# Moving the weight low-part subtraction for qkv and early attention-output slots from GpSimd to the vector engine

A Trainium2 kernel in raw Bass, reviewed for correctness before it was run.

## The reference

~~~python
import math
import jax, jax.numpy as jnp
from jax import lax
import numpy as np
D_MODEL = 1024
BATCH = 1
SEQ = 512
DEPTH = 2
DEC_BATCH = 8
DEC_SEQ = 16
PAST_LEN = 512
CHUNK = 64
N_AB = (DEPTH + 1) // 2
N_ATT = DEPTH // 2
D_A = D_MODEL // 2
HEAD_A = 64
H_A = D_A // HEAD_A
DECAY_LORA = 64
AAA_LORA = 64
GATE_LORA = 128
A_COLS = 3 * D_A + DECAY_LORA + AAA_LORA + GATE_LORA
LNX_EPS = 64e-5
D_B = D_MODEL - D_A
GROUP_CH = 16
N_GROUPS = D_B // GROUP_CH
P_STATE = 64
AB_COLS = A_COLS + D_B
HEAD_DIM = 64
N_HEADS = D_MODEL // HEAD_DIM
N_KV = 4
GQ = N_HEADS // N_KV
WINDOW = 128
WIN_CHUNKS = WINDOW // CHUNK
WIN_BUF = min(WINDOW, PAST_LEN)
QKV_COLS = (N_HEADS + 2 * N_KV) * HEAD_DIM
SCALE = HEAD_DIM ** -0.5
D_FF = 4 * D_MODEL
RMS_EPS = 1e-6
kernel_name = 'hybrid_rwkv7_s5_swa_stream_step'
def rms_norm(x, g):
    xf = x.astype(jnp.float32)
    y = xf * lax.rsqrt(jnp.mean(xf * xf, axis=-1, keepdims=True) + RMS_EPS)
    return (y * g.astype(jnp.float32)).astype(x.dtype)
def rwkv7_mix(za, shift_prev, s0, p):
    bsz, t, _ = za.shape
    f32 = jnp.float32
    z_prev = jnp.concatenate([shift_prev[:, None].astype(za.dtype), za[:, :-1]], axis=1)
    zs = za + p['mu'] * (z_prev - za)
    cuts = [D_A, 2 * D_A, 3 * D_A, 3 * D_A + DECAY_LORA, 3 * D_A + DECAY_LORA + AAA_LORA]
    r, k, v, wl, al, gl = jnp.split(zs, cuts, axis=-1)
    w = -jax.nn.softplus(-(p['w0'] + jnp.tanh(wl) @ p['w2']).astype(f32)) - 0.5
    decay = jnp.exp(-jnp.exp(w))
    a = jax.nn.sigmoid((p['a0'] + al @ p['a2']).astype(f32))
    g = (jax.nn.sigmoid(gl) @ p['g2']).astype(f32)
    def heads(u):
        return u.astype(f32).reshape(bsz, t, H_A, HEAD_A)
    r, k, v, decay, a = heads(r), heads(k), heads(v), heads(decay), heads(a)
    kk = k * p['k_k'].astype(f32).reshape(H_A, HEAD_A)
    kk = kk / jnp.maximum(jnp.sqrt(jnp.sum(kk * kk, axis=-1, keepdims=True)), 1e-12)
    k = k * (1.0 + (a - 1.0) * p['k_a'].astype(f32).reshape(H_A, HEAD_A))
    b_vec = kk * a
    def step(S, inp):
        r_t, w_t, k_t, v_t, kk_t, b_t = inp
        sa = jnp.einsum('bhvk,bhk->bhv', S, -kk_t)
        S = S * w_t[:, :, None, :] + sa[..., None] * b_t[:, :, None, :] + v_t[..., None] * k_t[:, :, None, :]
        return S, jnp.einsum('bhvk,bhk->bhv', S, r_t)
    xs = tuple(jnp.moveaxis(u, 1, 0) for u in (r, decay, k, v, kk, b_vec))
    s_final, o = lax.scan(step, s0.astype(f32), xs)
    o = jnp.moveaxis(o, 0, 1)
    mu = jnp.mean(o, axis=-1, keepdims=True)
    var = jnp.mean(jnp.square(o - mu), axis=-1, keepdims=True)
    o = ((o - mu) * lax.rsqrt(var + LNX_EPS)).reshape(bsz, t, D_A) * p['lnx_w'] + p['lnx_b']
    bonus = jnp.sum(r * k * p['r_k'].astype(f32), axis=-1, keepdims=True) * v
    o = (o + bonus.reshape(bsz, t, D_A)) * g
    return o.astype(za.dtype), za[:, -1], s_final
def s5_mix(u, h0_re, h0_im, p):
    bsz, t, _ = u.shape
    f32 = jnp.float32
    lam = lax.complex(jnp.minimum(p['lam_re'].astype(f32), -1e-4), p['lam_im'].astype(f32))
    dt = jnp.exp(p['log_dt'].astype(f32))[:, None]
    lam_dt = lam * dt
    lam_bar = jnp.exp(lam_dt)
    b = lax.complex(p['b_re'].astype(f32), p['b_im'].astype(f32))
    b_bar = ((lam_bar - 1.0) / lam)[..., None] * b
    uf = u.astype(f32)
    bu = jnp.einsum('gpc,btgc->btgp', b_bar, uf.reshape(bsz, t, N_GROUPS, GROUP_CH))
    cnt = jnp.ones((1, t, 1, 1), f32)
    def combine(e1, e2):
        n1, b1 = e1
        n2, b2 = e2
        return n1 + n2, jnp.exp(n2 * lam_dt) * b1 + b2
    _, h = lax.associative_scan(combine, (cnt, bu), axis=1)
    if h0_re is not None:
        h0 = lax.complex(h0_re.astype(f32), h0_im.astype(f32))
        pos = jnp.arange(1, t + 1, dtype=f32)[None, :, None, None]
        h = h + jnp.exp(pos * lam_dt) * h0[:, None]
    c = lax.complex(p['c_re'].astype(f32), p['c_im'].astype(f32))
    y = jnp.real(jnp.einsum('gcp,btgp->btgc', c, h)).reshape(bsz, t, D_B) + p['d'].astype(f32) * uf
    y = jax.nn.gelu(y)
    y = y * jax.nn.sigmoid(y @ p['w_glu'].astype(f32))
    h_last = h[:, -1]
    return y.astype(u.dtype), jnp.real(h_last), jnp.imag(h_last)
def ab_layer(x, g_norm, p, shift_prev, s_rwkv, h_re, h_im):
    z = rms_norm(x, g_norm) @ p['w_in']
    oa, shift_new, s_new = rwkv7_mix(z[..., :A_COLS], shift_prev, s_rwkv, p)
    ob, hr, hi = s5_mix(z[..., A_COLS:], h_re, h_im, p)
    y = x + jnp.concatenate([oa, ob], axis=-1) @ p['w_out']
    return y, s_new, shift_new, hr, hi
def qkv_heads(x, g_norm, p):
    bsz, t, _ = x.shape
    qkv = rms_norm(x, g_norm) @ p['w_qkv']
    q, k, v = jnp.split(qkv, [N_HEADS * HEAD_DIM, (N_HEADS + N_KV) * HEAD_DIM], axis=-1)
    q = rms_norm(q.reshape(bsz, t, N_KV, GQ, HEAD_DIM), p['q_norm'])
    k = rms_norm(k.reshape(bsz, t, N_KV, HEAD_DIM), p['k_norm'])
    return q, k, v.reshape(bsz, t, N_KV, HEAD_DIM)
def sink_softmax(s, valid, sink):
    s = jnp.where(valid, s, -jnp.inf)
    m = jnp.maximum(jnp.max(s, axis=-1, keepdims=True), sink)
    e = jnp.exp(s - m)
    return e / (jnp.sum(e, axis=-1, keepdims=True) + jnp.exp(sink - m))
def band_chunks(u):
    nc = u.shape[1]
    up = jnp.concatenate([jnp.zeros_like(u[:, :WIN_CHUNKS - 1]), u], axis=1)
    return jnp.concatenate([up[:, j:j + nc] for j in range(WIN_CHUNKS)], axis=2)
def attn_prompt(x, g_norm, p):
    bsz, t, _ = x.shape
    nc = t // CHUNK
    f32 = jnp.float32
    q, k, v = qkv_heads(x, g_norm, p)
    qc = q.reshape(bsz, nc, CHUNK, N_KV, GQ, HEAD_DIM).astype(f32)
    kb = band_chunks(k.reshape(bsz, nc, CHUNK, N_KV, HEAD_DIM)).astype(f32)
    vb = band_chunks(v.reshape(bsz, nc, CHUNK, N_KV, HEAD_DIM)).astype(f32)
    s = jnp.einsum('bnqkgd,bnskd->bnkgqs', qc, kb) * SCALE
    key_chunk = jnp.arange(nc)[:, None] - (WIN_CHUNKS - 1) + (jnp.arange(WIN_CHUNKS * CHUNK) // CHUNK)[None, :]
    valid = (key_chunk >= 0)[None, :, None, None, None, :]
    sink = p['sinks'].astype(f32).reshape(N_KV, GQ)[:, :, None, None]
    pr = sink_softmax(s, valid, sink)
    o = jnp.einsum('bnkgqs,bnskd->bnqkgd', pr, vb).reshape(bsz, t, N_HEADS * HEAD_DIM)
    y = x + o.astype(x.dtype) @ p['w_out']
    return y, k[:, t - WIN_BUF:], v[:, t - WIN_BUF:]
def attn_sample(x, g_norm, p, ck, cv):
    bsz, t, _ = x.shape
    f32 = jnp.float32
    q, k, v = qkv_heads(x, g_norm, p)
    kf = jnp.concatenate([ck.astype(k.dtype), k], axis=1)
    vf = jnp.concatenate([cv.astype(v.dtype), v], axis=1)
    qpos = PAST_LEN + jnp.arange(t)
    kpos = PAST_LEN - WIN_BUF + jnp.arange(WIN_BUF + t)
    diff = qpos[:, None] // CHUNK - kpos[None, :] // CHUNK
    valid = (diff >= 0) & (diff < WIN_CHUNKS) & (kpos[None, :] >= 0)
    s = jnp.einsum('bqkgd,bskd->bkgqs', q.astype(f32), kf.astype(f32)) * SCALE
    sink = p['sinks'].astype(f32).reshape(N_KV, GQ)[:, :, None, None]
    pr = sink_softmax(s, valid, sink)
    o = jnp.einsum('bkgqs,bskd->bqkgd', pr, vf.astype(f32)).reshape(bsz, t, N_HEADS * HEAD_DIM)
    y = x + o.astype(x.dtype) @ p['w_out']
    return y, kf[:, t:], vf[:, t:]
def ffn(x, g_norm, w1, w2):
    h = jnp.square(jax.nn.relu(rms_norm(x, g_norm) @ w1))
    return x + h @ w2
def setup_inputs(seed: int = 0) -> dict:
    key = jax.random.key(seed)
    ks = iter(jax.random.split(key, 48))
    def nrm(shape, scale):
        return scale * jax.random.normal(next(ks), shape, jnp.float32)
    def uni(shape, lo, hi):
        return jax.random.uniform(next(ks), shape, jnp.float32, lo, hi)
    n_idx = jnp.arange(P_STATE, dtype=jnp.float32)[None, None, :]
    return {
        'x_prompt': nrm((BATCH, SEQ, D_MODEL), 1.0),
        'x_sample': nrm((DEC_BATCH, DEC_SEQ, D_MODEL), 1.0),
        'state_rwkv': nrm((N_AB, DEC_BATCH, H_A, HEAD_A, HEAD_A), 0.5),
        'state_shift': nrm((N_AB, DEC_BATCH, A_COLS), 1.0),
        'state_ssm_re': nrm((N_AB, DEC_BATCH, N_GROUPS, P_STATE), 0.1),
        'state_ssm_im': nrm((N_AB, DEC_BATCH, N_GROUPS, P_STATE), 0.1),
        'cache_k': nrm((N_ATT, DEC_BATCH, WIN_BUF, N_KV, HEAD_DIM), 1.0),
        'cache_v': nrm((N_ATT, DEC_BATCH, WIN_BUF, N_KV, HEAD_DIM), 1.0),
        'norm_mix': 1.0 + nrm((DEPTH, D_MODEL), 0.02),
        'norm_ffn': 1.0 + nrm((DEPTH, D_MODEL), 0.02),
        'ab_w_in': nrm((N_AB, D_MODEL, AB_COLS), D_MODEL ** -0.5),
        'ab_mu': uni((N_AB, A_COLS), 0.0, 1.0),
        'rwkv_w0': uni((N_AB, D_A), -6.0, 0.0),
        'rwkv_w2': nrm((N_AB, DECAY_LORA, D_A), 0.1 * DECAY_LORA ** -0.5),
        'rwkv_a0': nrm((N_AB, D_A), 0.1),
        'rwkv_a2': nrm((N_AB, AAA_LORA, D_A), 0.1 * AAA_LORA ** -0.5),
        'rwkv_g2': nrm((N_AB, GATE_LORA, D_A), GATE_LORA ** -0.5),
        'rwkv_k_k': 0.85 + nrm((N_AB, D_A), 0.02),
        'rwkv_k_a': 1.0 + nrm((N_AB, D_A), 0.02),
        'rwkv_r_k': nrm((N_AB, H_A, HEAD_A), 0.1),
        'rwkv_lnx_w': 1.0 + nrm((N_AB, D_A), 0.02),
        'rwkv_lnx_b': nrm((N_AB, D_A), 0.02),
        's5_lam_re': -0.5 + nrm((N_AB, N_GROUPS, P_STATE), 0.01),
        's5_lam_im': math.pi * n_idx + nrm((N_AB, N_GROUPS, P_STATE), 0.01),
        's5_log_dt': uni((N_AB, N_GROUPS), math.log(1e-3), math.log(1e-1)),
        's5_b_re': nrm((N_AB, N_GROUPS, P_STATE, GROUP_CH), (2 * GROUP_CH) ** -0.5),
        's5_b_im': nrm((N_AB, N_GROUPS, P_STATE, GROUP_CH), (2 * GROUP_CH) ** -0.5),
        's5_c_re': nrm((N_AB, N_GROUPS, GROUP_CH, P_STATE), (2 * P_STATE) ** -0.5),
        's5_c_im': nrm((N_AB, N_GROUPS, GROUP_CH, P_STATE), (2 * P_STATE) ** -0.5),
        's5_d': nrm((N_AB, D_B), 1.0),
        's5_w_glu': nrm((N_AB, D_B, D_B), D_B ** -0.5),
        'ab_w_out': nrm((N_AB, D_A + D_B, D_MODEL), (D_A + D_B) ** -0.5),
        'att_w_qkv': nrm((N_ATT, D_MODEL, QKV_COLS), D_MODEL ** -0.5),
        'att_q_norm': 1.0 + nrm((N_ATT, HEAD_DIM), 0.02),
        'att_k_norm': 1.0 + nrm((N_ATT, HEAD_DIM), 0.02),
        'att_sinks': nrm((N_ATT, N_HEADS), 0.5),
        'att_w_out': nrm((N_ATT, N_HEADS * HEAD_DIM, D_MODEL), (N_HEADS * HEAD_DIM) ** -0.5),
        'ffn_w1': nrm((DEPTH, D_MODEL, D_FF), D_MODEL ** -0.5),
        'ffn_w2': nrm((DEPTH, D_FF, D_MODEL), D_FF ** -0.5),
    }
def reference(x_prompt, x_sample, state_rwkv, state_shift, state_ssm_re, state_ssm_im, cache_k, cache_v,
              norm_mix, norm_ffn, ab_w_in, ab_mu, rwkv_w0, rwkv_w2, rwkv_a0, rwkv_a2, rwkv_g2,
              rwkv_k_k, rwkv_k_a, rwkv_r_k, rwkv_lnx_w, rwkv_lnx_b,
              s5_lam_re, s5_lam_im, s5_log_dt, s5_b_re, s5_b_im, s5_c_re, s5_c_im, s5_d, s5_w_glu,
              ab_w_out, att_w_qkv, att_q_norm, att_k_norm, att_sinks, att_w_out, ffn_w1, ffn_w2):
    xp, xs = x_prompt, x_sample
    bp = xp.shape[0]
    p_rwkv, p_shift, p_re, p_im, p_k, p_v = [], [], [], [], [], []
    s_rwkv, s_shift, s_re, s_im, s_k, s_v = [], [], [], [], [], []
    for layer in range(DEPTH):
        i = layer // 2
        if layer % 2 == 0:
            pab = dict(w_in=ab_w_in[i], w_out=ab_w_out[i], mu=ab_mu[i], w0=rwkv_w0[i], w2=rwkv_w2[i],
                       a0=rwkv_a0[i], a2=rwkv_a2[i], g2=rwkv_g2[i], k_k=rwkv_k_k[i], k_a=rwkv_k_a[i],
                       r_k=rwkv_r_k[i], lnx_w=rwkv_lnx_w[i], lnx_b=rwkv_lnx_b[i],
                       lam_re=s5_lam_re[i], lam_im=s5_lam_im[i], log_dt=s5_log_dt[i],
                       b_re=s5_b_re[i], b_im=s5_b_im[i], c_re=s5_c_re[i], c_im=s5_c_im[i],
                       d=s5_d[i], w_glu=s5_w_glu[i])
            zero_shift = jnp.zeros((bp, A_COLS), xp.dtype)
            zero_rwkv = jnp.zeros((bp, H_A, HEAD_A, HEAD_A), jnp.float32)
            xp, st, sh, hr, hi = ab_layer(xp, norm_mix[layer], pab, zero_shift, zero_rwkv, None, None)
            p_rwkv.append(st); p_shift.append(sh); p_re.append(hr); p_im.append(hi)
            xs, st, sh, hr, hi = ab_layer(xs, norm_mix[layer], pab, state_shift[i], state_rwkv[i],
                                          state_ssm_re[i], state_ssm_im[i])
            s_rwkv.append(st); s_shift.append(sh); s_re.append(hr); s_im.append(hi)
        else:
            pat = dict(w_qkv=att_w_qkv[i], q_norm=att_q_norm[i], k_norm=att_k_norm[i],
                       sinks=att_sinks[i], w_out=att_w_out[i])
            xp, kn, vn = attn_prompt(xp, norm_mix[layer], pat)
            p_k.append(kn); p_v.append(vn)
            xs, kn, vn = attn_sample(xs, norm_mix[layer], pat, cache_k[i], cache_v[i])
            s_k.append(kn); s_v.append(vn)
        xp = ffn(xp, norm_ffn[layer], ffn_w1[layer], ffn_w2[layer])
        xs = ffn(xs, norm_ffn[layer], ffn_w1[layer], ffn_w2[layer])
    return (xp, xs,
            jnp.stack(p_rwkv), jnp.stack(p_shift), jnp.stack(p_re), jnp.stack(p_im),
            jnp.stack(p_k), jnp.stack(p_v),
            jnp.stack(s_rwkv), jnp.stack(s_shift), jnp.stack(s_re), jnp.stack(s_im),
            jnp.stack(s_k), jnp.stack(s_v))
_drawn_inputs = setup_inputs
def setup_inputs(seed=0):
    import zlib
    import numpy as np
    out = dict(_drawn_inputs(seed))
    spreads = {}
    factors = {'rwkv_w2': 8.0,
     'rwkv_k_k': 2.832,
     'rwkv_k_a': 2.93,
     'rwkv_lnx_w': 7.08,
     'rwkv_lnx_b': 7.155,
     's5_lam_re': 14.989,
     's5_c_re': 3.239,
     's5_c_im': 3.207,
     'att_q_norm': 8.0,
     'att_k_norm': 3.349,
     'att_sinks': 64.0}
    for name, (base, spread) in spreads.items():
        noise = np.random.default_rng([zlib.crc32(name.encode()), seed]).standard_normal(out[name].shape)
        drawn = base * np.exp(spread * noise) if base else spread * noise
        out[name] = __import__('jax').numpy.asarray(drawn.astype(out[name].dtype))
    for name, factor in factors.items():
        out[name] = (out[name] * factor).astype(out[name].dtype)
    return out
~~~

## The kernel before

This version passed the check below.

Parts that the change does not touch are left out, as marked.

~~~python
from contextlib import ExitStack
import concourse.bass as bass
from concourse import mybir
F32 = mybir.dt.float32
F32R = mybir.dt.float32r
ALU = mybir.AluOpType
ACT = mybir.ActivationFunctionType
AX = mybir.AxisListType
P = 128
D = 1024
KT = D // P
NP_TOK, NB, ST = 512, 8, 16
T = NP_TOK + NB * ST
HALF = T // 2
NPAIR = 4
A_TILES = 14
ZW = 1 + NP_TOK + NB * (1 + ST)
CH = 64
NCH = NP_TOK // CH
L5 = 8
NC5 = T // L5
NCP = NP_TOK // L5
NPR5 = 16
SLOT = 2048
FF_TILES = 8
BLK = 4 * P
PAIRS = FF_TILES // 2
FF_GROUPS = 4
KEYS = 80
EXPM05 = 0.6065306597126334
GELU_C = 0.7978845608028654
LORA_AT = ((17, 21), (17, 30))
GELU_ROOT = 0.044715 ** 0.5
TWO_PI_HI, TWO_PI_LO = 6.28125, 0.0019353071795864769
ROUND = 12582912.0
N_IN, N_OUT, N_FF, N_QKV = 9, 4, 4, 6
MLP = 2 * FF_GROUPS * N_FF
SLOTS = N_IN + N_OUT + MLP + N_QKV + N_OUT + MLP
AB_ORDER = [4, 5, 6, 7, 0, 1, 2, 3]
QKV_TILES = [8, 9, 10, 11, 0, 1, 2, 3, 4, 5, 6, 7]
NORM_TILES = [t for t in QKV_TILES if t < 10]
UNITS, KV_UNITS, N_EARLY = 20, 5, 15
GAPS = (18, 36, 57, 75, 96)
IN_TILES = [12, 13, 14, 15, 16, 17, 0, 1, 4, 5, 8, 9, 2, 3, 6, 7, 10, 11]
PRM = {}
# ... lines 46 to 51 left out
PRM_COLS = _at
C_ID, C_ONE, C_BD, C_PS, C_SS = 0, 1, 2, 3, 4
C_I64 = 5 * P
C_L1, C_U1, C_LV = C_I64 + 64, C_I64 + 128, C_I64 + 192
C_ROW = C_LV + 5 * 64
C_M16 = C_ROW + 4
C_CEN = C_M16 + 16
C_RST = C_CEN + P
CST_COLS = C_RST + T
def hybrid_step(nc, xT, w, prm, cst, shift, w2a2, g2, wglu, bc5, h05, s0, ckT, cv, cko, cvo,
                y, o_shift, o_srw, o_prw, o_s5p, o_s5s, o_kv, o_ck, o_cv):
    with ExitStack() as ctx:
        def sb(name, shape, dt=F32, c=ctx):
            return c.enter_context(nc.sbuf_tensor(name, shape, dt))
        PS = ctx.enter_context(nc.psum_tensor("PS", [P, 8, 512], F32))
        X = sb("X", [P, KT, T])
        WR = sb("WR", [P, 2, SLOT])
        PR = sb("PR", [P, PRM_COLS])
        CS = sb("CS", [P, CST_COLS])
        SC = sb("SC", [P, 4, T])
        ZL = sb("ZL", [P, A_TILES, 1 + NB])
        HP = sb("HP", [P, 8])
        OM = sb("OM", [P, A_TILES + NPAIR])
        SK = sb("SK", [P, 24])
        KN = sb("KN", [P, 20])
        with ExitStack() as c0:
            GM = sb("GM", [P, 5 * 512], F32, c0)
            TT = sb("TT", [P, 5 * 256], F32, c0)
            sb("PAD0", [P, 2304], F32, c0)
            AR2 = sb("AR2", [P, 5, 2, P], F32, c0)
            BX = sb("BX", [P, T], F32, c0)[:, :]
        with ExitStack() as c1:
            sb("PAD1", [P, 2, SLOT], F32, c1)
            WS = sb("WS", [P, 2, SLOT], F32, c1)
            sb("PAD2", [P, 7 * T * FF_TILES // 2], F32, c1)
            SAS = sb("SAS", [P, 5, BLK], F32, c1)
            sb("PAD3", [P, 2 * KT * T], F32, c1)
            SBS = sb("SBS", [P, 7, BLK], F32, c1)
        WH = sb("WH", [P, 2, SLOT], F32R)
        WL = sb("WL", [P, 2, SLOT], F32R)
        with ExitStack() as c1:
            HB2 = sb("HB2", [P, 2, PAIRS, 7 * HALF], F32R, c1)
            SA = sb("SA", [P, 5, BLK], F32R, c1)
            XH = sb("XH", [P, KT, T], F32R, c1)
            XL = sb("XL", [P, KT, T], F32R, c1)
            SB = sb("SB", [P, 7, BLK], F32R, c1)
        hb_flat = HB2[:, :, :, :].rearrange("p a i c -> p (a i c)")
        XHB, XLB = [hb_flat[:, a * KT * T:(a + 1) * KT * T].rearrange("p (k t) -> p k t", k=KT) for a in range(2)]
        with ExitStack() as c3:
            with ExitStack() as c10:
                GH = sb("GH", [P, 2, NCH, 64], F32, c10)
                GS = sb("GS", [P, 2, NB, 64], F32, c10)
                SG = sb("SG", [P, NCH + 1, 64], F32, c10)
                AR1 = sb("AR1", [P, 5, 2, P], F32, c10)
                TOK = sb("TOK", [P, 5, 5, P], F32, c10)
                AU = sb("AU", [P, 5, 2, 2, 64], F32, c10)
                XM = sb("XM", [P, 5 * 128], F32, c10)
                S0 = sb("S0", [P, NB, 64], F32, c10)
                SRO = sb("SRO", [P, NB, 64], F32, c10)
                PEND = sb("PEND", [P, 2, 16], F32, c10)
            sb("LOW", [P, 2 * KT, T], F32, c3)
            Z = sb("Z", [P, A_TILES, ZW], F32, c3)
            UF = sb("UF", [P, 4, L5, NC5], F32, c3)
            with ExitStack() as c4:
                CLB = sb("CLB", [P, 2, 4, L5 + 1, 16], F32, c4)
                M1T = sb("M1T", [P, 2, 4, P], F32, c4)
                M1 = sb("M1", [P, 2, 4, P], F32, c4)
                TM = sb("TM", [P, 4, 576], F32, c4)
                PW = sb("PW", [P, 2, NPR5, L5 + 1], F32, c4)
                BC = sb("BC", [P, 4, NPR5, 16], F32, c4)
                BB = sb("BB", [P, 2, NPR5, 16], F32, c4)
                S5 = sb("S5", [P, 16, NPR5], F32, c4)
                RHO = sb("RHO", [P, 4, NCP], F32, c4)
                HE = sb("HE", [P, 2, NPR5], F32, c4)
                HB = sb("HB", [P, 2, 3, NPR5, NB], F32, c4)
            XS, HS, GQ, GT = [UF[:, a].rearrange("p (i j) c -> p i j c", i=2) for a in range(4)]
            ET = SC[:, :, :].rearrange("p a c -> p (a c)")[:, 0:2 * NPR5 * NCP].rearrange("p (a b c) -> p a b c", a=2, b=NPR5)
            HS4 = TM[:, 0:2, 4 * NCP:8 * NCP].rearrange("p a (j c) -> p a j c", j=4)
            with ExitStack() as c5:
# ... lines 131 to 133 left out
                RKV = sb("RKV", [P, 3, T], F32, c5)
                TP = sb("TP", [P, 5, T], F32, c5)
                BETA = sb("BETA", [P, T], F32, c5)[:, :]
                GX = sb("GX", [P, T], F32, c5)[:, :]
            TL, BO, O0 = SC[:, 0:2], [SC[:, 2], Z[:, 12, 0:T], BX], SC[:, 3]
            WG = WR[:, 0].rearrange("p (k c) -> p k c", k=4)
            GO = [Z[:, 13, 0:T], GX, Z[:, 4, 0:T], Z[:, 8, 0:T]]
# ... lines 141 to 145 left out
        with ExitStack() as c7:
            sb("OUT_HI", [P, 6, T], F32, c7)
            EEA = sb("EEA", [P, 2, T], F32, c7)
            sb("OUT_LO", [P, 6, T], F32, c7)
            KSA = sb("KSA", [P, 2, NB, KEYS], F32, c7)
            Q = sb("Q", [P, 8, T], F32, c7)
            KR = sb("KR", [P, 2, T], F32, c7)
            VP = sb("VP", [P, 2, CH + T], F32, c7)
            KD = sb("KD", [P, 4, NP_TOK], F32, c7)
            sb("REST", [P, 2 * KT * T - 8 * T - 2 * T - 2 * (CH + T) - 4 * NP_TOK], F32, c7)
            KSB = sb("KSB", [P, 1, NB, KEYS], F32, c7)
            EEB = sb("EEB", [P, 2, T], F32, c7)
        XF = X[:, :, :].rearrange("p k t -> p (k t)")
        UC = XF[:, 0:2560].rearrange("p (a g c) -> p a g c", a=4, g=8)
        CLA = XF[:, 2560:3712].rearrange("p (i j t c) -> p i j t c", i=2, j=4, t=L5 + 1)
        TOE = XF[:, 3712:4736].rearrange("p (g c) -> p g c", g=8)
        GS5 = XF[:, 4736:4864]
        BBP = XF[:, 4864:5120].rearrange("p (i j c) -> p i j c", i=2, j=4)
        UD, YD = [nc.dram_tensor(n, (4, P, T), F32, kind="Internal").ap() for n in ("u_rows", "y_rows")]
        GD = nc.dram_tensor("g_rows", (4, P, P), F32, kind="Internal").ap()
        VS = XF[:, 1024:3072].rearrange("p (n c) -> p n c", n=NB)
        VW = XF[:, 3072:5120].rearrange("p (n c) -> p n c", n=NCH)
        PT = VP[:, :, :].rearrange("p i t -> p (i t)")[:, 0:1024].rearrange("p (g q) -> p g q", g=8)
        XD = nc.dram_tensor("x_spill", (P, KT, T), F32, kind="Internal").ap()
        sc_flat = SC[:, 2:4].rearrange("p a t -> p (a t)")
        RQ = sc_flat[:, 1024:1104].rearrange("p (k c) -> p k c", k=4)
        SM = sc_flat[:, 1104:1200].rearrange("p (u a g) -> p u a g", u=2, a=6)
        SPL = CS[:, C_PS * P:C_PS * P + 256]
        QS = sc_flat[:, 0:1024].rearrange("p (k b c) -> p k b c", k=4, b=NB)
        QSV = sc_flat[:, 0:1024].rearrange("p (k b a t) -> p k b a t", k=4, b=NB, a=2)
# ... lines 176 to 184 left out
        def w_block(r, low, b):
            if b < 4:
                return (WL if low else WH)[:, r, b * BLK:(b + 1) * BLK]
            n = 6 * r + 3 * low + b - 4
            return SA[:, n] if n < 5 else SB[:, n - 5]
# ... lines 190 to 199 left out
        FACTORS = [(A11, B11), (S1, T1), (A12, B21), (A22, T4), (S2, T2), (S4, B22), (S3, T3)]
        SUMS = (S1, S2, S4, S3)
# ... lines 202 to 207 left out
        LS, ARS = O0, [AR2, AR1]
# ... lines 209 to 214 left out
        IDN, ONES, BD = cstt(C_ID), cstt(C_ONE), cstt(C_BD)
        I64 = CS[:, C_I64:C_I64 + 64]
        RST = XF[:, 2560:2560 + T]
        RSTD = CS[:, C_RST:C_RST + T]
        CEN = CS[:, C_CEN:C_CEN + P]
        ROWM = CS[:, C_ROW:C_ROW + 4]
# ... lines 221 to 227 left out
        def sem(name):
            return ctx.enter_context(nc.semaphore(name))
# ... lines 230 to 232 left out
        w_in = [sem("w_in0"), sem("w_in1")]
        w_split = sem("w_split")
        wh_in = [sem("wh_in0"), sem("wh_in1")]
        unit_done = sem("unit_done")
        unit_evac = sem("unit_evac")
        sq_added = sem("sq_added")
# ... lines 239 to 286 left out
        AO = N_IN + N_OUT + MLP + N_QKV
# ... lines 288 to 296 left out
        mlp_stages = [[(f"{n}{l}{g}", N_FF) for g in range(FF_GROUPS) for n in ("up", "dn")] for l in range(2)]
        for name, n in [("in", N_IN), ("out", N_OUT)] + mlp_stages[0] + [("qkv", N_QKV), ("ao", N_OUT)] + mlp_stages[1]:
            stages[name] = (at, n)
            at += n
# ... lines 301 to 305 left out
        NORM_UNIT = {1: lambda k: unit0("out") + k + 1, 2: lambda k: unit0("dn03") + k + 1,
                     3: lambda k: unit0("ao") + k + 1}
        NORM_AT = {0: 0, 1: 2, 2: 3, 3: 4}
        GROUPS = [(0, 1), (2, 3), (4,)]
        BANK = [0, 2, 4]
        LEVELS = [5, 5, 3]
        LV_PAIR = sum(LEVELS)
        TOK_ORDER, TOK_BANK = [4, 0, 1, 2, 3], [4, 5, 4, 5, 4]
        NST = NCH - 1
        G_HI, G_LO, G_SUMS, G_DONE, G_ADDED = 44, 12, 32, 24, 20
# ... lines 316 to 325 left out
        UNIT_HI = [(0, 3), (7, 10), (14, 20), (28, 31)]
        SUMS_HI = [(18, 19, 20, 25), (26, 27, 28, 36), (37, 38, 39, 40), (41, 42, 43, 44)]
        UNIT_SUMS = [(0, 1), (4, 5), (8, 12), (19, 20)]
        SUMS_AT = [(10, 11, 12, 16), (17, 18, 19, 24), (25, 26, 27, 28), (29, 30, 31, 32)]
        PAIR_LO, SUMS_LO = [1, 2, 4, 6], [(3, 5), (7, 8), (9, 10), (11, 12)]
# ... lines 331 to 351 left out
        LN_AT = 272
# ... lines 353 to 365 left out
        def _(sp):
# ... lines 367 to 374 left out
            def load(i):
                for r in range(2):
                    sp.wait_ge(w_split, 4 * i + (2 * r - 2))
                    sp.dma_start(WR[:, r], w[bass.ds(2 * i + r, 1)].rearrange("a p c -> p (a c)")).then_inc(w_in[r], 16)
            def load_in(n):
                sp.wait_ge(w_split, 2 * n - 2)
                sp.dma_start(WR[:, n % 2], w[n]).then_inc(w_in[n % 2], 16)
            def toeplitz(j5):
# ... lines 383 to 401 left out
            load_in(9)
            sp.wait_ge(w_split, 2 * N_IN)
            sp.dma_start(WG, wglu).then_inc(glu_w_in, 16)
            for a in range(4):
# ... lines 406 to 418 left out
            sp.dma_start(WR[:, 0], w[N_IN + 1]).then_inc(w_in[0], 16)
            sp.wait_ge(w_split, 2 * N_IN + 2)
            sp.dma_start(WR[:, 1], w[N_IN + 2]).then_inc(w_in[1], 16)
            with sp.Fori((N_IN + 3) // 2, SLOTS // 2) as i:
                load(i)
            if SLOTS % 2:
                sp.wait_ge(w_split, 2 * (SLOTS - 2))
                sp.dma_start(WR[:, 0], w[SLOTS - 1]).then_inc(w_in[0], 16)
        @block.gpsimd
        def _(pool):
            def wslot(i):
                return w[i] if isinstance(i, int) else w[bass.ds(i, 1)].rearrange("a p c -> p (a c)")
            def split(r, k):
                pool.wait_ge(unit_done, 4 * k + (2 * r - 2))
                pool.dma_start(WH[:, r], wslot(2 * k + r)).then_inc(wh_in[r], 16)
                pool.wait_ge(w_in[r], 16 * k + 16)
                pool.wait_ge(wh_in[r], 16 * k + 16)
                nc.gpsimd.tensor_tensor(WL[:, r], WR[:, r], WH[:, r].bitcast(F32), ALU.subtract).then_inc(w_split, 2)
            def split_down(l, g, i):
                slot = stages[f"dn{l}0"][0] + i
                r, k = slot % 2, slot // 2
                pool.wait_ge(unit_done, 16 * g + 2 * (slot - 1))
                pool.dma_start(WH[:, r, 0:3 * BLK], w[bass.ds(8 * g + slot, 1), :, 0:3 * BLK].rearrange("a p c -> p (a c)")
                               ).then_inc(wh_in[r], 16)
                pool.wait_ge(w_in[r], 64 * g + (16 * k + 16))
                pool.wait_ge(wh_in[r], 64 * g + (16 * k + 16))
                pool.wait_ge(sums_ready, sums(l, g, SUMS_AT[1][2] if i == 0 else SUMS_AT[i][3]))
                for b in (A11, A12, A22):
                    cols = slice(b * BLK, (b + 1) * BLK)
                    last = nc.gpsimd.tensor_tensor(WL[:, r, cols], WR[:, r, cols], WH[:, r, cols].bitcast(F32), ALU.subtract)
                last.then_inc(w_split, 2)
            def split_up(l, g, i):
                slot = stages[f"up{l}0"][0] + i
                r, k = slot % 2, slot // 2
                pool.wait_ge(unit_done, 16 * g + 2 * (slot - 1))
                pool.dma_start(WH[:, r], w[bass.ds(8 * g + slot, 1)].rearrange("a p c -> p (a c)")).then_inc(wh_in[r], 16)
                pool.wait_ge(w_in[r], 64 * g + (16 * k + 16))
                pool.wait_ge(wh_in[r], 64 * g + (16 * k + 16))
                nc.gpsimd.tensor_tensor(WL[:, r], WR[:, r], WH[:, r].bitcast(F32), ALU.subtract).then_inc(w_split, 2)
            def mlp(l):
                with pool.Fori(0, FF_GROUPS) as g:
                    for i in range(N_FF):
                        split_up(l, g, i)
                    for i in range(N_FF):
                        split_down(l, g, i)
            o = sequencer(pool, pool_seq)
            gt, M, A, S_ = nc.gpsimd.tensor_tensor, ALU.mult, ALU.add, ALU.subtract
            def mix(tile, dst):
                zp = Z[:, tile, 1 + NP_TOK:ZW].rearrange("p (b t) -> p b t", b=NB)
                ds_ = dst[:, NP_TOK:T].rearrange("p (b t) -> p b t", b=NB)
                gt(dst[:, 0:NP_TOK], Z[:, tile, 0:NP_TOK], Z[:, tile, 1:1 + NP_TOK], S_)
                o(gt(ds_, zp[:, :, 0:ST], zp[:, :, 1:1 + ST], S_))
                o(gt(dst, dst, prm_col("mu", tile).broadcast_to((P, T)), M))
                gt(dst[:, 0:NP_TOK], dst[:, 0:NP_TOK], Z[:, tile, 1:1 + NP_TOK], A)
                return gt(ds_, ds_, zp[:, :, 1:1 + ST], A)
            def masked(a, src):
                four = (P, 4, 2, 64)
                return gt(TM3[:, a].rearrange("p b (h k) -> p b h k", h=2), src.unsqueeze(1).broadcast_to(four),
                          ROWM.unsqueeze(2).unsqueeze(3).broadcast_to(four), M).then_inc(um_ready, 1)
            def rwkv():
                pool.wait_ge(mixed, 3)
                mix(0, RKV[:, 0]).then_inc(r_mixed, 1)
                pool.wait_ge(unit_done, 2 * N_IN)
                nc.gpsimd.memset(SG[:, 0], 0.0).then_inc(rwkv_zeros, 1)
                for p in range(NPAIR):
                    pool.wait_ge(tr_done, 5 * p + 5)
                    pool.wait_ge(tok_ready, 5 * p + 1)
                    masked(0, TOK[:, 4, 0].rearrange("p (h k) -> p h k", h=2))
                    masked(2, TOK[:, 4, 2].rearrange("p (h k) -> p h k", h=2))
                    pool.wait_ge(au_ready, 3 * p + 1)
                    masked(1, AU[:, 4, :, 1])
            pool.dma_start(WH[:, 0], w[0]).then_inc(wh_in[0], 16)
            pool.wait_ge(wh_in[0], 16)
            pool.wait_ge(w_split, 2)
            pool.dma_start(WH[:, 1], w[1]).then_inc(wh_in[1], 16)
            pool.wait_ge(cst_in, 16)
            for i in range(2, N_IN):
                pool.wait_ge(unit_done, 2 * i - 2)
                pool.dma_start(WH[:, i % 2], w[i]).then_inc(wh_in[i % 2], 16)
            rwkv()
            pool.wait_ge(gh_done, 2 * NPAIR)
            pool.wait_ge(ro_done, NPAIR)
            pool.wait_ge(ab_out, NPAIR - 1)
            for i in range(N_IN, N_IN + N_OUT):
                split(i % 2, i // 2)
            mlp(0)
            for i in range(AO - N_QKV, AO + N_OUT):
                split(i % 2, i // 2)
            mlp(1)
        @block.tensor
        def _(pe):
            mm, tr = nc.tensor.matmul, nc.tensor.transpose
            def norm(L):
                if L == 0:
                    pe.wait_ge(ones_in, 16)
                pe.wait_ge(sq_added, (KT - 1) * (L + 1))
                for h in range(2):
                    last = mm(PS[:, 4 + h, 0:HALF], ONES, SC[:, 3, h * HALF:(h + 1) * HALF], start=True, stop=True)
                last.then_inc(norm_sum, 1)
            def xn_wait(n):
                def wait(k):
                    pe.wait_ge(xn_hi, n * KT + k + 1)
                    pe.wait_ge(xn_lo, n * KT + k + 1)
                return wait
            def slot_as_ready(name, xh, xl, kt, wait, order, L=None):
                s0 = stages[name][0]
                if name == "in":
                    pe.wait_ge(wh_in[0], 16)
                else:
                    pe.wait_ge(w_split, 2 * s0 + 2)
                wh = WH[:, s0 % 2].rearrange("p (k c) -> p k c", k=kt)
                wl = WL[:, s0 % 2].rearrange("p (k c) -> p k c", k=kt)
                if s0 > 0:
                    pe.wait_ge(unit_evac, 2 * s0 - (2 if name == "qkv" else 0))
                for n, k in enumerate(order):
                    wait(n)
                    if name == "in" and n == 1:
                        pe.wait_ge(w_split, 2)
                        for j in range(2):
                            for h in range(2):
                                mm(PS[:, 2 * j + h, 0:HALF], wl[:, order[0], j * P:(j + 1) * P],
                                   xh[:, order[0], h * HALF:(h + 1) * HALF], start=False, stop=False)
                    for j in range(2):
                        for h in (range(2) if kt == KT else [j]):
                            out = PS[:, 2 * j + (h if kt == KT else 0), 0:HALF]
                            cols = slice(h * HALF, (h + 1) * HALF)
                            wc = slice(j * P, (j + 1) * P) if kt == KT else slice(0, P)
                            mm(out, wh[:, k, wc], xh[:, k, cols], start=(n == 0), stop=False)
                            mm(out, wh[:, k, wc], xl[:, k, cols], start=False, stop=False)
                            if name != "in" or n > 0:
                                last = mm(out, wl[:, k, wc], xh[:, k, cols], start=False, stop=(n == kt - 1))
                        if n == kt - 1:
                            last.then_inc(unit_done, 1)
                    if L is not None and n == (KT - 1 if L == 0 else 2):
                        norm(L)
            def slot(name, i, u, xh, xl, kt, first=None, between=None):
                s0 = stages[name][0]
                par = (s0 + u) % 2
                pe.wait_ge(w_split, 2 * i + 2 * (s0 + 1))
                wh = WH[:, par].rearrange("p (k c) -> p k c", k=kt)
                wl = WL[:, par].rearrange("p (k c) -> p k c", k=kt)
                for j in range(2):
# ... lines 561 to 567 left out
                    for h in (range(2) if kt == KT else [j]):
# ... lines 569 to 571 left out
                        for k in range(kt):
# ... lines 573 to 575 left out
                            if h == 1 and k == kt - 1 and between:
                                last.then_inc(unit_done, 1)
                            if between:
                                between(48 * j + 24 * h + 3 * k + 3)
                    if not between:
                        last.then_inc(unit_done, 1)
            def stage(name, xh, xl, kt, wait=None, order=None, L=None):
                if wait:
# ... lines 584 to 727 left out
            QUADS = [(c, hh) for c in range(2) for hh in range(2)]
# ... lines 729 to 1108 left out
            def ao_part(j, ks):
                s0 = stages["ao"][0]
                wh = WH[:, s0 % 2].rearrange("p (k c) -> p k c", k=KT)
                wl = WL[:, s0 % 2].rearrange("p (k c) -> p k c", k=KT)
                wc = slice(j * P, (j + 1) * P)
                for k in ks:
# ... lines 1115 to 1120 left out
                    if k == KT - 1:
                        last.then_inc(unit_done, 1)
            def qkv_attention():
                slot_as_ready("qkv", XH, XL, KT, xn_wait(3), range(KT), 2)
# ... lines 1125 to 1127 left out
                for p in range(3):
                    slot("qkv", 3 + p, 3 + p, XH, XL, KT, between=lambda n: gap(p, n))
                pe.wait_ge(w_split, 2 * AO + 2)
                ao_part(0, (0, 1))
                query_sums(3)
# ... lines 1133 to 1155 left out
                slot("ao", 1, 1, XHB, XLB, KT)
                with pe.Fori(1, N_OUT // 2) as i:
                    for u in range(2):
                        slot("ao", 2 * i + u, u, XHB, XLB, KT)
            def up_slot(l, g, i):
                at = stages[f"up{l}0"][0] + i
                wh, wl = [x[:, at % 2].rearrange("p (k c) -> p k c", k=KT) for x in (WH, WL)]
                pe.wait_ge(w_split, 16 * g + 2 * (at + 1))
                for j in range(2):
                    if i == 0:
# ... lines 1166 to 1174 left out
                    for h in range(2):
                        out, cols = PS[:, 4 * (i % 2) + 2 * j + h, 0:HALF], slice(h * HALF, (h + 1) * HALF)
                        for k in range(KT):
                            mm(out, wh[:, k, wc], XH[:, k, cols], start=(k == 0), stop=False)
                            mm(out, wh[:, k, wc], XL[:, k, cols], start=False, stop=False)
                            last = mm(out, wl[:, k, wc], XH[:, k, cols], start=False, stop=(k == KT - 1))
                    last.then_inc(unit_done, 1)
            def down_slot(l, g, s):
                at = stages[f"dn{l}0"][0] + s
# ... lines 1184 to 1193 left out
                def bank_free(n):
# ... lines 1195 to 1202 left out
                    elif s > 0 and n == 6:
                        pe.wait_ge(unit_evac, 16 * g + (2 * at - 1))
                pe.wait_ge(w_split, 16 * g + 2 * (at + 1))
                pe.wait_ge(h_lo, los(l, g, PAIR_LO[2] if s == 0 else SUMS_LO[s][0]))
                if s == 0:
# ... lines 1208 to 1213 left out
                for n in range(P6 if s == 0 else P1, 7):
# ... lines 1215 to 1218 left out
                    if n == P7:
                        last.then_inc(unit_done, 2)
                    else:
                        last.then_inc(product_done, 1)
# ... lines 1223 to 1248 left out
        def _(act):
# ... lines 1250 to 1625 left out
            def qkv_attention():
# ... lines 1627 to 1642 left out
                for q in range(UNITS + 1):
# ... lines 1644 to 1658 left out
                    if q == 15:
                        act.wait_ge(unit_done, end_unit("qkv"))
                        cached_keys(3)
                out_high(17)
# ... lines 1663 to 1687 left out
        def _(dve):
# ... lines 1689 to 1691 left out
            M, A, S_ = ALU.mult, ALU.add, ALU.subtract
# ... lines 1693 to 1706 left out
            def evac_in(u):
                dve.wait_ge(unit_done, u + 1)
                tile, bank = IN_TILES[u], {2: 6, 3: 4}.get(u, 2 * (u % 2))
                ps, c0 = [PS[:, bank, 0:HALF], PS[:, bank + 1, 0:HALF]], NP_TOK - HALF
# ... lines 1711 to 1998 left out
            def finish_5(p):
                dve.wait_ge(ln_sum, 3 * p + 3)
                tt(Z[:, p, 0:T].rearrange("p (h t) -> p h t", h=2), halves(ln_bank(p)), h2(LC(p)), M).then_inc(ab_out, 1)
            def low_parts(i):
                r, k = i % 2, i // 2
                dve.wait_ge(w_in[r], 16 * k + 16)
                dve.wait_ge(wh_in[r], 16 * k + 16)
                tt(WL[:, r], WR[:, r], WH[:, r].bitcast(F32), S_).then_inc(w_split, 2)
            def in_stage(steps):
                tables, inputs, turns = steps, s5_inputs(), s5_turns()
# ... lines 2009 to 2011 left out
                next(tables)
                low_parts(1)
                rstd(0)
                next(tables)
# ... lines 2016 to 2018 left out
                next(tables)
                low_parts(2)
                evac_in(1)
                evac_in(2)
# ... lines 2023 to 2026 left out
                next(turns)
                low_parts(3)
                next(turns)
                next(turns)
                s5_powers(0)
                evac_in(5)
                s5_outs(0)
                low_parts(4)
                evac_in(6)
                next(turns)
# ... lines 2037 to 2039 left out
                s5_kernel(0)
                low_parts(5)
                next(turns)
                dve.wait_ge(ud_out[1], 16)
# ... lines 2044 to 2049 left out
                evac_in(9)
                low_parts(6)
                s5_kernel(1)
                gelu_arg(0)
# ... lines 2054 to 2057 left out
                s5_powers(3)
                low_parts(7)
                evac_in(12)
                s5_outs(2)
# ... lines 2062 to 2067 left out
                s5_outs(3)
                low_parts(8)
                s5_kernel(3)
                s5_states(3)
# ... lines 2072 to 2249 left out
            def add_tiles(name, L):
                dve.wait_ge(unit_evac, unit0(name))
                for k in range(KT):
                    u = unit0(name) + k
                    dve.wait_ge(unit_done, u + 1)
                    xk = h2(X[:, k])
                    if name == "out" or k == 0:
# ... lines 2257 to 2261 left out
            def chain_sums(l, g, s):
# ... lines 2263 to 2265 left out
                if s >= 2:
                    dve.wait_ge(unit_done, 16 * g + 2 * (at - 1))
                dve.wait_ge(w_in[r], 64 * g + (16 * (at // 2) + 16))
                tt(sum_block(r, S1), raw[3], raw[2], A).then_inc(sums_ready, 1)
# ... lines 2270 to 2273 left out
            def third_sum(l, g, s):
                at = stages[f"dn{l}0"][0] + s
                r = at % 2
                dve.wait_ge(unit_done, 16 * g + 2 * (at - 1))
                tt(sum_block(r, S3), WR[:, r, 0:BLK], WR[:, r, 3 * BLK:4 * BLK], S_).then_inc(sums_ready, 1)
            def sums_low(l, g, s, ns):
# ... lines 2280 to 2285 left out
            def up_pair(l, g, i):
# ... lines 2287 to 2290 left out
                def evacuate(j):
                    dve.wait_ge(unit_done, 16 * g + (u + j + 1))
                    stt(h2(SC[:, j]), halves(bank + 2 * j), 0.0, h2(RSTD), ALU.max, M).then_inc(unit_evac, 1)
                def low(src, b, n, hi):
# ... lines 2295 to 2324 left out
            def add_products(l, g, s, L=None):
                u = unit0(f"dn{l}0") + 2 * s
                quarters = X[:, 2 * s:2 * s + 2].rearrange("p k (h t) -> p (k h) t", h=2)
                def add(n, to, count):
                    if n < P7:
                        dve.wait_ge(product_done, done(l, g, 6 * s + n + 1))
                    else:
                        dve.wait_ge(unit_done, 16 * g + (u + 2))
                    if n in (P5, P6):
                        dve.wait_ge(x_added, added(l, g, 5 * s + n))
# ... lines 2335 to 2387 left out
            def qkv_evac(j):
                u0, tile = unit0("qkv"), QKV_TILES[j]
                dve.wait_ge(unit_done, u0 + j + 1)
                dst = Q[:, tile] if tile < 8 else (KR[:, tile - 8] if tile < 10 else VP[:, tile - 10, CH:CH + T])
                tt(h2(dst), halves(2 * (j % 2)), h2(RSTD), M).then_inc(unit_evac, 1)
# ... lines 2393 to 2400 left out
            def new_keys(kv):
                if kv == 2:
                    dve.wait_ge(sc_done, KV_UNITS)
                if kv == 3:
                    dve.wait_ge(unit_done, end_unit("qkv"))
                for half in range(2):
                    last = v.tensor_copy(KS(kv)[64 * half:64 * half + 64, :, CH:KEYS],
                                         KR[64 * (kv % 2):64 * (kv % 2) + 64, kv // 2, NP_TOK:T].rearrange("p (b t) -> p b t", b=NB))
                last.then_inc(ks_ready, 1)
            def sample_queries(p):
                dve.wait_ge(qk_spread, p + 1)
                tt(QSV[:, p].rearrange("p b a t -> p a b t"),
                   Q[:, 2 * p:2 * p + 2, NP_TOK:T].rearrange("p a (b t) -> p a b t", b=NB),
                   PS[:, 0 if p < 3 else 3, 0:256].rearrange("p (a b t) -> p a b t", a=2, b=NB), M).then_inc(qs_ready, 1)
            def unit_views(i):
                kv, kk = i // KV_UNITS, P if i % KV_UNITS < 4 else KEYS
                sink = (SK[:, 4 * kv:4 * kv + 4].rearrange("p (a b) -> p a b", a=2) if kk == P
                        else SK[:, 16 + 2 * kv:18 + 2 * kv].unsqueeze(2).broadcast_to((P, 2, 2)))
                ps = PS[:, 4:6, 0:2 * kk].rearrange("p h (a k) -> p h a k", a=2)
                sm = [SM[:, i % 2, a, 0:4].rearrange("p (h a) -> p h a", h=2) for a in range(6)]
                e = ee(i)[:, 0:4 * kk].rearrange("p (h a k) -> p h a k", h=2, a=2)
                return ps, sink, sm, e, (P, 2, 2, kk)
            def less_max(i):
                kv, t = i // KV_UNITS, i % KV_UNITS
                ps, sink, sm, e, shape = unit_views(i)
                dve.wait_ge(sc_done, i + 1)
                if t == 0:
                    for half in range(2):
                        pv = PS[0:64, 4 + half, 0:256].rearrange("p (a k) -> p a k", a=2)
                        last = v.memset(pv[:, :, 0:64], -1e30)
                    o(last)
                o(v.tensor_reduce(sm[0], ps, AX.X, ALU.max))
                if t < 4:
                    dve.wait_ge(qk_inv, 2 * kv + 1)
                    o(tt(sm[0], sm[0], RQ[:, kv].rearrange("p (a t h) -> p t h a", a=2, h=2)[:, t], M))
                o(stt(sm[1], sm[0], -1.0, sink, M, ALU.min))
                tt(sm[2], sm[1], sink, S_).then_inc(sm_sub, 1)
            def over_sum(i):
                ps, sink, sm, e, shape = unit_views(i)
                dve.wait_ge(sm_exp, i + 1)
                o(tt(sm[4], sm[4], sm[3], A))
                o(v.reciprocal(sm[5], sm[4]))
                tt(e, e, sm[5].unsqueeze(3).broadcast_to(shape), M).then_inc(sm_p, 1)
            def out_low(i):
                dve.wait_ge(o_hi, i + 1)
                ps, dst = o_tiles(i, XLB)
                _, hi = o_tiles(i, XHB)
                tt(dst, ps, hi.bitcast(F32), S_).then_inc(o_lo, 1)
            def qkv_attention():
                dve.wait_ge(unit_done, unit0("qkv"))
                v.memset(VP[:, :, 0:CH], 0.0).then_inc(kv_ready, 1)
                qkv_evac(0)
                qkv_evac(1)
                qkv_evac(2)
                key_norm(0)
                qkv_evac(3)
                key_norm(1)
                dup_keys()
                new_keys(0)
                new_keys(1)
                qkv_evac(4)
                qkv_evac(5)
                for q in range(UNITS + 1):
                    p, n = q // KV_UNITS, q % KV_UNITS
                    if n == 2 and p < 3:
                        qkv_evac(6 + 2 * p)
                    if n == 4 and p < 3:
                        qkv_evac(7 + 2 * p)
                    if n == 0 and p < 4:
                        query_inv(p)
                    if q >= 4:
                        out_low(q - 4)
                    if n == (3 if p < 3 else 1):
                        sample_queries(p)
                    if q >= 1:
                        less_max(q - 1)
                    if n == 0 and p < 4:
                        spread_in(p)
                    if q >= 1:
                        over_sum(q - 1)
                    if q in (6, 16):
                        new_keys(2 + q // 16)
                out_low(17)
                out_low(18)
                out_low(19)
            dve.wait_ge(shift_ready, 16)
            v.tensor_copy(Z[:, :, 0:1], ZL[:, :, 0:1])
            zt = Z[:, :, 1 + NP_TOK:ZW].rearrange("p a (b t) -> p a b t", b=NB)
            v.tensor_copy(zt[:, :, :, 0], ZL[:, :, 1:1 + NB])
            dve.wait_ge(params_in, 16)
            ts(OM[:, 0:A_TILES], prm_cols("mu"), -1.0, 1.0, M, A)
            ts(OM[:, A_TILES:A_TILES + NPAIR], prm_cols("k_a"), 0.5, None, M)
            o(ts(HP[:, :], PR[:, PRM["w0"][0]:PRM["w0"][0] + 8], 0.5, None, M))
            o(ts(SK[:, :], PR[:, PRM["sinkp"][0]:PRM["sinkp"][0] + 24], -1.0, None, M))
            steps = s5_scalars()
            next(steps)
            for k in range(KT):
                norm_low(0, 0, k)
                if k == 0:
                    dve.wait_ge(w_in[0], 16)
                    dve.wait_ge(wh_in[0], 16)
                    tt(WL[:, 0], WR[:, 0], WH[:, 0].bitcast(F32), S_).then_inc(w_split, 2)
            in_stage(steps)
            rwkv()
            add_tiles("out", 1)
            rstd(1)
            mlp(0, FF_GROUPS - 1)
            ff_group(0, FF_GROUPS - 1, 2)
            rstd(2)
            qkv_attention()
            add_tiles("ao", 3)
            rstd(3)
            mlp(1, FF_GROUPS)
SHAPES = [(P, KT, T), (P, A_TILES, 1 + NB), (NPAIR, P, NB, 64), (NPAIR, P, 64), (P, 2, NPR5), (P, 2, NPR5, NB),
          (P, 2, 2, 256), (NB, 112 * 256), (NB, 112 * 256)]
def constants():
    import numpy as np
    r, c = np.arange(P)[:, None], np.arange(P)[None, :]
    tiles = [r == c, r >= 0 * c, r // 64 == c // 64]
    r, c = r % 64, c[:, 0:64]
    for ch in (CH, ST):
        same = r // ch == c // ch
        tiles += [same & (r < c), same & (r <= c)]
    tiles.append(r == c)
    pair = (r // 2 == c // 2)
    tiles += [pair & (r >= c), pair & (r <= c)]
    for m in (2, 4, 8, 16, 32):
        tiles.append((r // (2 * m) == c // (2 * m)) & (r % (2 * m) >= m) & (c % (2 * m) < m) | (r == c))
    tiles.append(r // ST == np.arange(4)[None, :])
    tiles.append(r % ST == np.arange(16)[None, :])
    tiles.append(tiles[0] - tiles[2] / 64.0)
    t = np.arange(T)
# ... lines 2533 to 2536 left out
def kernel(**inputs):
# ... lines 2538 to 2570 left out
    parts += [np.tile(x["att_q_norm"][0], 2)[:, None], np.tile(x["att_k_norm"][0], 2)[:, None]]
# ... lines 2572 to 2584 left out
    ckT = np.tile(ck[:, 64:].transpose(3, 2, 0, 1), (2, 1, 1, 1))
# ... lines 2586 to 2593 left out
    args = [nc.dram_tensor(n, a.shape, mybir.dt.from_np(a.dtype), kind="ExternalInput").ap() for n, a in ins.items()]
    args += [nc.dram_tensor(f"out_{i}", s, F32, kind="ExternalOutput").ap() for i, s in enumerate(SHAPES)]
# ... lines 2596 to 2614 left out
~~~

## The change

During the attention stage, GpSimd subtracts the high part of every weight slot from the full weight to form `WL`, and the tensor engine waits for that result. The change leaves GpSimd only the `WH` DMAs for slots 47 to 52. The vector engine does those six subtractions through `low_parts`, placed between its attention steps, as the input stage already does. GpSimd keeps the first two qkv slots and takes the work back for the last two attention-output slots.

~~~diff
--- before.py
+++ after.py
@@ -501,9 +501,14 @@
             pool.wait_ge(ab_out, NPAIR - 1)
             for i in range(N_IN, N_IN + N_OUT):
                 split(i % 2, i // 2)
             mlp(0)
-            for i in range(AO - N_QKV, AO + N_OUT):
+            for i in range(AO - N_QKV, AO - N_QKV + 2):
+                split(i % 2, i // 2)
+            for i in range(AO - N_QKV + 2, AO + 2):
+                pool.wait_ge(unit_done, 2 * i - 2)
+                pool.dma_start(WH[:, i % 2], w[i]).then_inc(wh_in[i % 2], 16)
+            for i in range(AO + 2, AO + N_OUT):
                 split(i % 2, i // 2)
             mlp(1)
         @block.tensor
         def _(pe):
@@ -2451,14 +2456,17 @@
                 v.memset(VP[:, :, 0:CH], 0.0).then_inc(kv_ready, 1)
                 qkv_evac(0)
                 qkv_evac(1)
                 qkv_evac(2)
+                dve.wait_ge(w_split, 2 * (AO - N_QKV + 2))
+                low_parts(AO - N_QKV + 2)
                 key_norm(0)
                 qkv_evac(3)
                 key_norm(1)
                 dup_keys()
                 new_keys(0)
                 new_keys(1)
+                low_parts(AO - N_QKV + 3)
                 qkv_evac(4)
                 qkv_evac(5)
                 for q in range(UNITS + 1):
                     p, n = q // KV_UNITS, q % KV_UNITS
@@ -2479,11 +2487,14 @@
                     if q >= 1:
                         over_sum(q - 1)
                     if q in (6, 16):
                         new_keys(2 + q // 16)
+                    if q in (2, 6, 11):
+                        low_parts(AO - 2 + q // 5)
                 out_low(17)
                 out_low(18)
                 out_low(19)
+                low_parts(AO + 1)
             dve.wait_ge(shift_ready, 16)
             v.tensor_copy(Z[:, :, 0:1], ZL[:, :, 0:1])
             zt = Z[:, :, 1 + NP_TOK:ZW].rearrange("p a (b t) -> p a b t", b=NB)
             v.tensor_copy(zt[:, :, :, 0], ZL[:, :, 1:1 + NB])
~~~

## The check

The check is the build for the chip, then a run in the instruction-level simulator with its race detector on. The run must end, and the outputs must be finite and agree with the reference within bounds. The ways it can end:

A. it passes
B. a data race: two accesses to the same memory (SBUF, PSUM or DRAM) that nothing orders, a PSUM bank conflict among them
C. a semaphore race: a wait that different increments can meet, or an increment or clear that is not ordered with a wait and can change what the wait sees
D. deadlock or hang: instructions wait on each other for ever, whether the build finds the cycle, the simulator stops, or the run times out
E. NaN or inf turns up in an output or on the way
F. wrong values: finite, but they differ from the reference by more than the check allows
G. a read of memory that was never written or still holds another tile's data, or an access out of bounds
H. the build refuses the kernel: no space, an operand or instruction that the hardware rules do not allow, or a check of the builder such as low-precision accumulation
I. the chip stops the program with an error

## The review, before the run

**Numbers.** `AO = 9 + 4 + 32 + 6 = 51`. The qkv slots are 45..50 and the ao slots 51..54. GpSimd splits 45 and 46, only starts the `WH` DMA for 47..52, then splits 53 and 54. The vector engine calls `low_parts` for 47, 48, 49, 50, 51 (`AO - 2 + q // 5` at q = 2, 6, 11) and 52 (`AO + 1`). Each slot is split once and adds 2 to `w_split`, so totals match every wait.

**WL and WH reuse.** `low_parts(i)` has no `unit_done` wait of its own. It waits for `wh_in[r]`, and that DMA starts after `pool.wait_ge(unit_done, 2 * i - 2)`, when slot i-2 is finished. The overwrite of `WL[:, r]` is therefore ordered behind its last matmul. The input stage uses the same pattern. Two DMAs on one `wh_in[r]` are separated through `w_split`, the matmuls and `unit_done`. Safe.

**WR reuse.** SP's `load` waits for `w_split` at 2·slot − 2, which covers the split of slot−2, provided that increments arrive in slot order.

**Deadlock.**
- `low_parts(47)` needs `unit_done` 92, and `qkv_evac(2)` already waited for 93.
- 48 needs 94, which `qkv_evac(3)` already waited for.
- 49 needs 96, which `qkv_evac(5)` already waited for.
- 50 needs 98 (`qkv_evac(7)` at q = 4), and 51 needs 100 (`qkv_evac(9)` at q = 9).
- 52 needs 102, and `qkv_evac(11)` at q = 14 already waited for that.
- Each `low_parts` comes before the vector engine waits for anything from the slot that it feeds. No cycle found.

**Shapes and numerics.** The subtraction, operands and dtypes are those that `low_parts` already uses in the input stage. No PSUM is touched.

**Order of increments on `w_split`.** The semaphore now has two producers, so both handovers need an edge.

GpSimd to vector: slot 47's DMA does not prove that the subtraction of slot 46 has completed. The change adds `dve.wait_ge(w_split, 2 * (AO - N_QKV + 2))`, that is 94. This handover is closed.

Vector to GpSimd: `low_parts(AO + 1)` for slot 52 should raise the count from 104 to 106, and `split` of slot 53 from 106 to 108. Slot 53 on GpSimd waits for three things:
- `unit_done` ≥ 2·53 − 2 = 104, the end of slot 51;
- `w_in[1]`, whose SP load waits only for `w_split` ≥ 104, which slot 51's subtraction supplies;
- its own `wh_in[1]`.

None of these follows the vector engine's slot 52. The end of slot 51 needs `out_low(19)`, but `low_parts(AO + 1)` comes after `out_low(19)` in the vector program. The tensor engine's wait for 106 in `slot("ao", 1, 1, ...)` comes after `unit_done` 104, so it does not hold GpSimd back. There is no counterpart such as a GpSimd wait for `w_split` ≥ 106.

The increment for 53 can therefore come before that for 52. Two waits for 106 could then be met by the wrong one. The tensor engine could read `WL[:, 0]` before slot 52's low part is written. SP could load slot 54 over `WR[:, 0]` while the vector engine still reads it.

In likely simulated time the vector engine wins. It needs one 2048-element subtraction, while GpSimd must first complete a 1 MiB DMA and then a slower subtraction. Wrong values are therefore unlikely to appear, but a detector that asks what orders the increments should object. The earlier handover after the input stage had such an edge, because GpSimd waited for `ab_out` from the vector engine.

Least trusted place: the `split` of slot 53 right after the DMA-only loop. What remains uncertain is whether omitted lines add an edge and how strictly the detector treats two producers.

A 0.22, B 0.07, C 0.64, D 0.03, E 0.005, F 0.015, G 0.01, H 0.005, I 0.005

Forecast: C.

## The result

The version failed with a semaphore race.

~~~text
SemaphoreRace: Pool (I-469) increments semaphore 114:w_split from 106 to 108 and is not ordered after SP (I-14519)'s wait for it >= 106, which can be met by DVE (I-13974) (incremented it to 106) and also by this update: on hardware the wait may pass after either.
~~~

## The repair

A later version passed the same check. Against the failing version:

~~~diff
--- before.py
+++ after.py
@@ -501,18 +501,19 @@
             pool.wait_ge(ab_out, NPAIR - 1)
             for i in range(N_IN, N_IN + N_OUT):
                 split(i % 2, i // 2)
             mlp(0)
             for i in range(AO - N_QKV, AO - N_QKV + 2):
                 split(i % 2, i // 2)
             for i in range(AO - N_QKV + 2, AO + 2):
                 pool.wait_ge(unit_done, 2 * i - 2)
                 pool.dma_start(WH[:, i % 2], w[i]).then_inc(wh_in[i % 2], 16)
+            pool.wait_ge(w_in[(AO + 3) % 2], 16 * ((AO + 3) // 2) + 16)
             for i in range(AO + 2, AO + N_OUT):
                 split(i % 2, i // 2)
             mlp(1)
         @block.tensor
         def _(pe):
             mm, tr = nc.tensor.matmul, nc.tensor.transpose
             def norm(L):
                 if L == 0:
                     pe.wait_ge(ones_in, 16)
~~~

## Why

**The fault.** `w_split` rises by 2 for each weight slot, and every printed wait on it assumes that the increments arrive in slot order: a value of 2(n + 1) is meant to say that slots 0 to n are split. With `AO = 9 + 4 + 32 + 6 = 51`, the change gives slots 47 to 52 to the vector engine and leaves 45, 46, 53 and 54 to GpSimd. The producer therefore changes twice, between 46 and 47 and between 52 and 53.

The first change is guarded by `dve.wait_ge(w_split, 2 * (AO - N_QKV + 2))`, a wait for 94, the value after slot 46. The second has no counterpart. GpSimd leaves the loop that only starts `WH` DMAs and goes directly into `for i in range(AO + 2, AO + N_OUT): split(i % 2, i // 2)`.

**What the split of slot 53 waits for.**
- `pool.wait_ge(unit_done, 4 * k + (2 * r - 2))` with k = 26, r = 1 asks for 104, the end of slot 51.
- `w_in[1]` must reach 432. SP starts that load after `w_split` ≥ 104, which slot 51 supplies.
- `wh_in[1]` must reach 432, by GpSimd's own DMA.

None of these comes after `low_parts(AO + 1)`, the vector engine's last call in `qkv_attention`, which should take the count from 104 to 106.

**The message.** SP's loop reaches slot 54 at i = 27, r = 0, and `sp.wait_ge(w_split, 4 * i + (2 * r - 2))` asks for 106. In the run the vector engine raised the count to 106 and GpSimd took it "from 106 to 108", the intended order. With nothing ordering the two, GpSimd's increment could also have been the one that made 106. SP would then load slot 54 over `WR[:, 0]` while the vector engine still had slot 52 to subtract from it. The tensor engine's wait for 106 in `slot("ao", 1, 1, XHB, XLB, KT)` is exposed in the same way: it guards `WL[:, 0]`. The tool names only SP's wait.

**The repair.** The single added line, `pool.wait_ge(w_in[(AO + 3) % 2], 16 * ((AO + 3) // 2) + 16)`, waits for `w_in[0]` ≥ 448. Slot 54 is the 28th even slot, and 28 × 16 = 448, so this is the completion of slot 54's load. SP issues that load only after its wait for 106. At that point GpSimd has not yet contributed slot 53, so only the vector engine's increment can have satisfied SP. The chain is: vector subtraction of slot 52, SP's wait, the load, then GpSimd's split of 53. The two increments now have one order, and a value of 106 again means that slot 52 is done, for the tensor engine too.

This is a cure and not a silencing: the ordering that the waits rely on now exists. It adds no cycle, since slot 54's load needs slot 52's split and not slot 53's. `split` of slot 54 would wait for the same 448 anyway. The line brings that wait forward by one slot, so slot 53 now waits for slot 54's load. Every other line of the change stays as it was, and the later version passed.

**Not settled.** A direct `pool.wait_ge(w_split, 2 * (AO + 2))` would mirror the vector engine's guard and should give the same order with less delay; not run. The cost of the chosen wait is not shown.

## On a chip

The fault could do harm on a chip: the engines run independently and meet only through semaphores, as the Trainium skill says in "Trainium Architecture — The Big Picture", and the count does not tell whose increment reached 106. If GpSimd's came first, SP could overwrite `WR[:, 0]` too early and the tensor engine could read a stale `WL[:, 0]`; this rests on the code. In the simulated run the vector engine came first, and no chip run is shown.

## The review in hindsight

The review was right, and it named the place and the value. The deciding step was to treat `w_split` as a counter with two producers and to examine both handovers. It listed the three waits in front of slot 53 and concluded "None of these follows the vector engine's slot 52". The guard on the first handover, a wait for 94, made the missing one at 106 easy to state. SP's wait for slot 54, which the tool reports, is one of the two waits that the review predicted.

It also kept likely values apart from proven order: it judged that the vector engine would win in simulated time and still chose C over F. The message confirms both: it reports a semaphore race, and the vector engine did make 106.

One small step has no printed support: "The end of slot 51 needs `out_low(19)`" depends on tensor-engine waits that the listing leaves out. The conclusion does not need it, but it does need that the end of slot 51 waits for nothing after `out_low(19)` in the vector program, which rests on the same left-out waits.

## What to carry to other kernels

When work that increments a counting semaphore moves from one engine to another for part of a sequence, check every change of producer in both directions. For each, write down the value at the handover and find the wait that puts the new producer's first increment after the old producer's last one. A wait on data from two steps earlier, or on the engine's own DMA, does not by itself give that order. Correct arrival order in one simulated run does not close the question, as here the counts arrived as intended and the detector still refused.
